# A change to a kernel

A Trainium2 kernel in Tile. Each change is traced through the code before it is run; then its result is given, and at the end why.

## The inputs

From the reference program:

~~~python
D_MODEL = 1024
BATCH = 1
SEQ = 1024
DEPTH = 1
DEC_BATCH = 1
DEC_SEQ = 64
PAST_LEN = 512
CHUNK = 64
N_META = 16
HEAD_DIM = 64
D_ATT = D_MODEL // 2
D_CONV = D_MODEL - D_ATT
N_HEADS = D_ATT // HEAD_DIM
N_KV = 2
GROUP = N_HEADS // N_KV
KV_DIM = N_KV * HEAD_DIM
WINDOW = 128
BAND_CHUNKS = -(-WINDOW // CHUNK) + 1
CONV_W = 31
RMS_EPS = 1e-6
LN_EPS = 1e-5
ATTN_SCALE = HEAD_DIM ** -0.5
SPLIT_IDX = [D_ATT, D_ATT + KV_DIM, D_ATT + 2 * KV_DIM, 2 * D_ATT + 2 * KV_DIM,
             2 * D_ATT + 2 * KV_DIM + 2 * D_CONV]
D_IN = 2 * D_ATT + 2 * KV_DIM + 3 * D_CONV
kernel_name = "hymba_swa_sink_conformer_conv_stream_step"
_drawn_inputs = setup_inputs
def setup_inputs(seed: int = 0) -> dict:
    key = jax.random.key(seed)
    ks = jax.random.split(key, 18)
    rows = min(WINDOW, PAST_LEN)
    f32 = jnp.float32
    nrm = lambda k, shp: jax.random.normal(k, shp, f32)
    return {
        "x_prompt": nrm(ks[0], (BATCH, SEQ, D_MODEL)),
        "x_sample": nrm(ks[1], (DEC_BATCH, DEC_SEQ, D_MODEL)),
        "cache_k": nrm(ks[2], (DEPTH, DEC_BATCH, rows, N_KV, HEAD_DIM)),
        "cache_v": nrm(ks[3], (DEPTH, DEC_BATCH, rows, N_KV, HEAD_DIM)),
        "state_conv": 0.5 * nrm(ks[4], (DEPTH, DEC_BATCH, CONV_W - 1, D_CONV)),
        "meta_tokens": nrm(ks[5], (N_META, D_MODEL)),
        "g_pre": 1.0 + 0.05 * nrm(ks[6], (DEPTH, D_MODEL)),
        "w_in": nrm(ks[7], (DEPTH, D_MODEL, D_IN)) * D_MODEL ** -0.5,
        "sinks": 0.5 * nrm(ks[8], (DEPTH, N_HEADS)),
        "g_att": 1.0 + 0.05 * nrm(ks[9], (DEPTH, D_ATT)),
        "conv_w": nrm(ks[10], (DEPTH, CONV_W, D_CONV)) * CONV_W ** -0.5,
        "ln_g": 1.0 + 0.05 * nrm(ks[11], (DEPTH, D_CONV)),
        "ln_b": 0.02 * nrm(ks[12], (DEPTH, D_CONV)),
        "w_pw": nrm(ks[13], (DEPTH, D_CONV, D_CONV)) * D_CONV ** -0.5,
        "g_conv": 1.0 + 0.05 * nrm(ks[14], (DEPTH, D_CONV)),
        "w_out": nrm(ks[15], (DEPTH, D_ATT + D_CONV, D_MODEL)) * (D_ATT + D_CONV) ** -0.5,
        "g_post": 1.0 + 0.05 * nrm(ks[16], (DEPTH, D_MODEL)),
    }
def setup_inputs(seed=0):
    import zlib
    import numpy as np
    out = dict(_drawn_inputs(seed))
    spreads = {}
    factors = {'sinks': 8.0, 'ln_b': 5.586}
    for name, (base, spread) in spreads.items():
        noise = np.random.default_rng([zlib.crc32(name.encode()), seed]).standard_normal(out[name].shape)
        drawn = base * np.exp(spread * noise) if base else spread * noise
        out[name] = __import__('jax').numpy.asarray(drawn.astype(out[name].dtype))
    for name, factor in factors.items():
        out[name] = (out[name] * factor).astype(out[name].dtype)
    return out
~~~

## The kernel

This version passes the check below. Parts that the changes do not touch are left out, as marked.

~~~python
from contextlib import ExitStack, contextmanager
import numpy as np
import concourse.bass as bass
import concourse.tile as tile
from concourse import mybir
from concourse.masks import make_identity
from concourse._compat import with_exitstack
F32 = mybir.dt.float32
F32R = mybir.dt.float32r
AF = mybir.ActivationFunctionType
ALU = mybir.AluOpType
P = 128
D = 1024
SEQ = 1024
DEC = 64
META = 16
NTOK = SEQ + DEC + META
NQ = SEQ + DEC
KT = D // P
HD = 64
NH = 8
W = 31
LEFT = W - 1
UW = LEFT + SEQ + LEFT + DEC
HW = UW - LEFT
SOFF = SEQ + LEFT
CH = ((0, 384), (384, 768), (768, NTOK))
LNC = ((0, 280), (280, 560), (560, 840), (840, HW))
LNR = ((0, 384), (384, 768), (768, HW))
NCHUNK = SEQ // HD
MB = META + 2
PB = MB + 2 * HD
NKEY = 3 * HD + MB
RMS_EPS = 1e-6
LN_EPS = 1e-5
QT, AT, BT, GAT, GBT = 0, 4, 8, 12, 16
KM, VM = 20, 21
PW = 22
WORDER = [AT, BT, AT + 1, BT + 1, KM, AT + 2, BT + 2, VM, AT + 3, BT + 3] + [
    QT, QT + 1, QT + 2, QT + 3, GBT, GBT + 1, GBT + 2, GAT, GAT + 1, GBT + 3, GAT + 2, GAT + 3, PW, PW + 1]
@with_exitstack
def layer_kernel(ctx: ExitStack, tc: tile.TileContext, x, x_fm, w_in, w_pw, w_out, vec, g_post,
# ... lines 43 to 46 left out
    def prio(p):
        old = tc.cur_priority
        tc.cur_priority = p
        yield
        tc.cur_priority = old
    keep = tc.keep_in_program_order
    pinned = [True]
    class Engine:
        def __init__(self, engine):
            self.engine = engine
        def __getattr__(self, name):
            op = getattr(self.engine, name)
            def call(*a, **k):
                ins = op(*a, **k)
                return keep(ins) if pinned[0] else ins
            return call
    act, dve, pool = Engine(nc.scalar), Engine(nc.vector), Engine(nc.gpsimd)
    def mm(*a, **k):
        return tc.keep_in_program_order(nc.tensor.matmul(*a, **k))
    def tp(*a, **k):
        return tc.keep_in_program_order(nc.tensor.transpose(*a, **k))
    const = ctx.enter_context(tc.tile_pool(name="const", bufs=1))
    bigp = ctx.enter_context(tc.tile_pool(name="bigp", bufs=1))
    wp = ctx.enter_context(tc.tile_pool(name="wp", bufs=2))
    m4 = ctx.enter_context(tc.tile_pool(name="m4", bufs=2))
    sm = ctx.enter_context(tc.tile_pool(name="sm", bufs=2))
    psum = ctx.enter_context(tc.tile_pool(name="psum", bufs=1, space=bass.MemoryType.PSUM))
    def ps_tile(tag, bufs, name):
        return psum.tile([P, 512], F32, tag=tag, bufs=bufs, name=name)
    def chunks(ap):
        return ap.rearrange("p (c q) -> p c q", q=HD)
    def mm_ps(name):
        return ps_tile("mm", 3, name)
    def qtile(name, shape, dt=F32):
        return sm.tile(list(shape), dt, tag="qb", bufs=1, name=name)
    def any_ps(i, name):
        return ps_tile(*(("mm", 3), ("s", 2), ("pt", 2))[i % 3], name)
    def slot(tag, name, shape=(P, 1152), dt=F32):
        return m4.tile(list(shape), dt, tag=tag, bufs=4 if tag == "B" else 2, name=name)
    URG = -100000
    ident = const.tile([P, P], F32, name="ident")
    make_identity(nc, ident)
    ones_m = const.tile([P, P], F32, name="ones_m")
    dve.memset(ones_m, 1.0 / 512.0)
    small = const.tile([P, 21], F32, name="small")
# ... lines 92 to 96 left out
    vt = const.tile([P, 28 + 4 * W], F32, name="vec_t")
    bias = const.tile([P, 2, 4, NKEY], F32, name="bias")
    vE = const.tile([P, P], F32, name="vE")
    vO = const.tile([P, P], F32, name="vO")
    vtok = sm.tile([P, 9, P], F32, tag="vT", bufs=1, name="vtok")
    H = const.tile([P, 4, HW], F32, name="H")
# ... lines 103 to 107 left out
    def conv_w(i, j):
        return vt[:, 28 + i * W + j:29 + i * W + j]
# ... lines 110 to 112 left out
    def load_raw(p, parts=((0, KT),)):
        if p < len(WORDER) and (p not in raws or parts[0][0]):
            m = WORDER[p]
            src = w_in[m] if m < PW else w_pw[m - PW]
            if not parts[0][0]:
                raws[p] = wp.tile([P, KT, P], F32, tag="wraw", bufs=2, name=f"wraw{m}") if p != 2 else None
            for a, b in parts:
                if p == 2:
                    dst = halves[a] = sm.tile([P, 4, P], F32, tag="asq", bufs=2, name=f"wraw{m}_{a}")
                else:
                    dst = raws[p][:, a:b]
                nc.sync.dma_start(dst, src[:, a * P:b * P].rearrange("p (k c) -> p k c", c=P))
    def split_w(p, on_dve=False, dst=None, a=0, b=KT):
        hi_w(p, on_dve, dst, a, b)
        lo_w(p, a, b)
    def hi_w(p, on_dve=False, dst=None, a=0, b=KT):
        m = WORDER[p]
        load_raw(p)
        if not a:
            pre[m] = dst or (wp.tile([P, KT, P], F32R, tag="whi", name=f"whi{m}"),
                             wp.tile([P, KT, P], F32R, tag="wlo", name=f"wlo{m}"))
        raw, hi = halves[a] if p == 2 else raws[p][:, a:b], pre[m][0][:, a:b]
        if on_dve:
            dve.tensor_copy(hi, raw)
        else:
            act.activation(hi, raw, AF.Copy)
    def lo_w(p, a=0, b=KT):
        hi, lo = (t[:, a:b] for t in pre[WORDER[p]])
        raw = halves[a] if p == 2 else raws[p][:, a:b]
        dve.tensor_tensor(out=lo, in0=raw, in1=hi.bitcast(F32), op=ALU.subtract)
    def ahead(mi, n):
        p = WORDER.index(mi)
        if n == 0:
            load_raw(p + 2)
        if n == (0 if AT <= mi < BT else 2 if BT <= mi < GAT else 1):
            split_w(p + 1)
    KG = ((0, 3), (3, 6), (6, KT))
    xT = [bigp.tile([P, KT, 2, b - a], F32R, tag=f"big{n}", name=f"xT{n}") for n, (a, b) in enumerate(CH)]
# ... lines 151 to 155 left out
    xk = sm.tile([P, 1008], F32, tag="kT", bufs=1, name="xk")
    xs = sm.tile([P, 672], F32, tag="sq", bufs=1, name="xs")
    Hflat = H.rearrange("p a b -> p (a b)")
    def width(n):
        return CH[n][1] - CH[n][0]
    def load_x(n, g, parts=None):
        w = width(n)
        a, b = KG[g]
        if (n, g) not in xg:
            t = slot(("T", "P", "B")[g], f"x{n}_{g}") if n < 2 else (xk, vtok.rearrange("p t c -> p (t c)"), xs)[g]
            xg[n, g] = t[:, :(b - a) * w].rearrange("p (k t) -> p k t", t=w)
        o = KT * CH[n][0]
        for c, d in parts or ((a, b),):
            keep(nc.sync.dma_start(xg[n, g][:, c - a:d - a], x_fm[:, o + c * w:o + d * w].rearrange("p (k t) -> p k t", t=w)))
    def x_tiles(n):
        w = width(n)
        return [(j, o, min(P, w - o)) for j, o in enumerate(range(0, w, P))]
    def load_rows(n, *tiles):
        for j in tiles:
            _, o, w = x_tiles(n)[j]
            s = len(rows) % 4
            t = rows[n, j] = Hflat[:w, s * D:(s + 1) * D]
            keep(nc.sync.dma_start(t, x[CH[n][0] + o:CH[n][0] + o + w]))
    def square_rows(n, j):
        if j == 0:
            rx[n] = sm.tile([P, 4], F32, tag="rln", bufs=2, name=f"rx{n}")
            pool.memset(rx[n], 1.0)
        t = rows[n, j]
        w = t.shape[0]
        out = xT[2].rearrange("p k s t -> p (k s t)")[:w, :D]
        act.activation(out, t, AF.Square, accum_out=rx[n][:w, j:j + 1])
    def stat_x(n):
        r = rx[n]
        dve.tensor_scalar(out=r[:, :3], in0=r[:, :3], scalar1=1.0 / D, scalar2=RMS_EPS, op0=ALU.mult, op1=ALU.add)
        pool.tensor_tensor(out=r[:, :3], in0=r[:, :3], in1=mhalf.broadcast_to([P, 3]), op=ALU.pow)
    def split_x(n, k):
        hi_x(n, k)
        lo_x(n, k)
    def hi_x(n, k):
        src = xg[n, k // 3][:, k % 3]
        hi = xT[n][:, k, 0, :]
        act.activation(hi, src, AF.Copy, scale=g_pre[:, k:k + 1])
    def lo_x(n, k):
        src = xg[n, k // 3][:, k % 3]
        hi, lo = xT[n][:, k, 0, :], xT[n][:, k, 1, :]
        dve.scalar_tensor_tensor(out=lo, in0=src, scalar=g_pre[:, k:k + 1], in1=hi.bitcast(F32),
                                 op0=ALU.mult, op1=ALU.subtract)
    def rstd_of(dst, ss, r, n):
        dve.tensor_scalar(out=ss[:r, 0:1], in0=ss[:r, 0:1], scalar1=1.0 / n, scalar2=RMS_EPS,
                                op0=ALU.mult, op1=ALU.add)
        pool.tensor_tensor(out=dst[:r], in0=ss[:r, 0:1], in1=mhalf[:r], op=ALU.pow)
    def renorm(k):
        xf = xg[0, k // 3][:, k % 3]
        dve.scalar_tensor_tensor(out=xf, in0=xf, scalar=g_pre[:, k:k + 1], in1=rbc[0], op0=ALU.mult, op1=ALU.mult)
    def resplit(g):
        a, b = KG[g]
        xf = xg[0, g]
        hi, lo = xT[0][:, a:b, 0, :], xT[0][:, a:b, 1, :]
        act.activation(hi, xf, AF.Copy)
        dve.tensor_tensor(out=lo, in0=xf, in1=hi.bitcast(F32), op=ALU.subtract)
    def diag_x(n):
        r = rx[n]
        diag[n] = sm.tile([P, 384], F32, tag="gate", bufs=7, name=f"xd{n}")
        for j, o, w in x_tiles(n):
            dve.tensor_scalar(out=diag[n][:, o:o + w], in0=ident[:, :w], scalar1=r[:, j:j + 1],
                              scalar2=512.0, op0=ALU.mult, op1=ALU.mult)
    def bcast_x(n):
        w = width(n)
        ps = ps_tile("pt", 2, f"xr{n}")
        mm(ps[:, :w], lhsT=ones_m, rhs=diag[n][:, :w], start=True, stop=True)
        rbc[n] = ps[:, :w]
        if n == 0:
            rbc[n] = sm.tile([P, 384], F32, tag="gate", bufs=7, name="rbc")
            act.activation(rbc[n], ps[:, :w], AF.Copy)
    def scale_x(n, g):
        a, b = KG[g]
        dve.tensor_tensor(out=xg[n, g], in0=xg[n, g],
                          in1=rbc[n].unsqueeze(1).broadcast_to([P, b - a, width(n)]), op=ALU.mult)
    KS = [(k, s) for k in range(KT) for s in range(3)]
    SK = [(k, s) for k in range(KT) for s in range(2)] + [(k, 2) for k in range(KT)]
    HK = [(k, s) for k in range(KT) for s in (0, 2, 1)]
    def unit(mi, n, done, seq=None, ps=None):
        c0, c1 = CH[n]
        if mi not in (KM, VM) and not (AT <= mi < GAT):
            c1 = min(c1, NQ)
        wd = c1 - c0
        box = []
        first = seq is not None
        seq = seq or (KS if n else SK)
        def step(k, s):
            def go():
                if not box:
                    box.append(ps_tile(*ps, f"g{mi}_{n}") if ps else mm_ps(f"g{mi}_{n}"))
                    if not first:
                        ahead(mi, n)
                hi, lo = pre[mi]
                lw, part = ((hi, 0), (hi, 1), (lo, 0))[s]
                mm(box[0][:, :wd], lhsT=lw[:, k, :], rhs=xT[n][:, k, part, :wd],
                   start=((k, s) == seq[0]), stop=((k, s) == seq[-1]))
                if (k, s) == seq[-1]:
                    with prio(URG):
                        done(box[0], n, c0, c1)
            return go
        return [step(k, s) for k, s in seq]
    queue = []
    taps = []
    pace = [9.2, 0]
    def tick():
        if taps:
            pace[1] += 1
            if pace[1] >= pace[0]:
                pace[1] -= pace[0]
                f, j = taps.pop(0)
                f(j)
    def fill(k):
        for _ in range(min(k, len(queue))):
            queue.pop(0)()
            tick()
    def drain():
        fill(len(queue))
    def ucols(c0, c1):
        out = []
        for a, b, off in ((0, SEQ, LEFT), (SEQ, NQ, 2 * LEFT), (NQ, NTOK, LEFT - NTOK)):
            s, e = max(c0, a), min(c1, b)
            if s < e:
                out.append((s, e, s + off))
        return out
    us = {}
    late = []
    def ab_units(i, seqs=(None,) * 3, bps=(("s", 2),) * 3):
        out = []
        pas = {}
        sgs = {}
        def start():
            us[i] = u = slot("B", f"u{i}")
            dve.memset(u[:, 0:LEFT - META], 0.0)
            nc.sync.dma_start(u[:, LEFT + SEQ:LEFT + SEQ + LEFT], stateT[:, i, :])
        def done_a(ps, n, c0, c1):
            if n == 0:
                start()
            pas[n] = ps
            if n in sgs:
                glu(sgs[n], n, c0, c1)
        def done_b(pb, n, c0, c1):
            if n or i > 1:
                sg = new_sg(n)
                act.activation(sg[:, :c1 - c0], pb[:, :c1 - c0], AF.Sigmoid)
                sgs[n] = sg
                if n in pas:
                    glu(sg, n, c0, c1)
                return
            box = []
            def first():
                sg = new_sg(n)
                box.append(sg)
                dve.tensor_tensor(out=sg, in0=pb[:, :384], in1=rbc[0], op=ALU.mult)
                act.activation(sg, sg, AF.Sigmoid)
            def second():
                dve.tensor_tensor(out=box[0], in0=box[0], in1=rbc[0], op=ALU.mult)
                glu(box[0], n, c0, c1)
            late.extend((first, second))
        def new_sg(n):
            return sm.tile([P, 384], F32, tag="gate", bufs=7, name=f"sg{i}_{n}")
        def glu(sg, n, c0, c1):
            u = us[i]
            for s, e, o in ucols(c0, c1):
                dve.tensor_tensor(out=u[:, o:o + e - s], in0=pas[n][:, s - c0:e - c0],
                                        in1=sg[:, s - c0:e - c0], op=ALU.mult)
            if n == 2:
                conv(i)
        for n in range(3):
            out.append((unit(AT + i, n, done_a, seqs[n]), unit(BT + i, n, done_b, seqs[n], bps[n])))
        return out
    def conv_outs(i):
        u = us[i]
        ps = ps_tile("pt", 2, f"uo{i}")
        tp(ps[:LEFT, 0:P], u[:, SEQ:SEQ + LEFT], ident)
        tp(ps[:LEFT, P:2 * P], u[:, UW - LEFT:UW], ident)
        so = sm.tile([P, 2 * P], F32, tag="gate", bufs=7, name=f"uso{i}")
        act.activation(so[:LEFT], ps[:LEFT, :2 * P], AF.Copy)
        nc.sync.dma_start(nc_p[:, i * P:(i + 1) * P], so[:LEFT, 0:P])
        nc.sync.dma_start(nc_s[:, i * P:(i + 1) * P], so[:LEFT, P:2 * P])
    def conv(i):
        u = us[i]
        h = H[:, i, :]
        def tap(j):
            if j == 0:
                keep(dve.tensor_scalar(out=h, in0=u[:, 0:HW], scalar1=conv_w(i, 0), scalar2=None,
                                             op0=ALU.mult))
            else:
                keep(dve.scalar_tensor_tensor(out=h, in0=u[:, j:j + HW], scalar=conv_w(i, j), in1=h,
                                                    op0=ALU.mult, op1=ALU.add))
        taps.extend([(tap, j) for j in range(W)])
    def gtile(name):
        return sm.tile([P, 384], F32, tag="gate", bufs=7, name=name)
    rln = {}
    def ln_pre(n):
        a, b = LNR[n]
        hc = H[:, :, a:b]
        t = sqc[:, a:b]
        dve.tensor_tensor(out=t, in0=hc[:, 0], in1=hc[:, 1], op=ALU.add)
        dve.tensor_tensor(out=t, in0=t, in1=hc[:, 2], op=ALU.add)
        dve.tensor_tensor(out=t, in0=t, in1=hc[:, 3], op=ALU.add)
    def ln_mean(n):
# ... lines 360 to 372 left out
    def ln_tiles(n):
        a, b = LNR[n]
        return [(j, o, min(P, b - a - o)) for j, o in enumerate(range(0, b - a, P))]
    def ln_var(n):
        a, b = LNR[n]
        ps = mm_ps(f"var{n}")
        r = rln[n] = sm.tile([P, 4], F32, tag="rln", bufs=2, name=f"rln{n}")
        dve.memset(r, 1.0)
        for j, o, w in ln_tiles(n):
            mm(ps[:w, 2 * j:2 * j + 2], lhsT=sqc[:, a + o:a + o + w], rhs=ones_m[:, 0:2], start=True, stop=True)
        for j, o, w in ln_tiles(n):
            dve.tensor_scalar(out=r[:w, j:j + 1], in0=ps[:w, 2 * j:2 * j + 1], scalar1=LN_EPS,
                                    scalar2=None, op0=ALU.add)
        nt = len(ln_tiles(n))
        pool.tensor_tensor(out=r[:, :nt], in0=r[:, :nt], in1=mhalf.broadcast_to([P, nt]), op=ALU.pow)
    def ln_diag(n):
        a, b = LNR[n]
        d = sqc[:, a:b]
        for j, o, wt in ln_tiles(n):
            dve.tensor_scalar(out=d[:, o:o + wt], in0=ident[:, :wt], scalar1=rln[n][:, j:j + 1],
                                    scalar2=512.0, op0=ALU.mult, op1=ALU.mult)
    def ln_scale(n):
        a, b = LNR[n]
        w = b - a
        hc = H[:, :, a:b]
        ps = mm_ps(f"rstd{n}")
        mm(ps[:, :w], lhsT=ones_m, rhs=sqc[:, a:b], start=True, stop=True)
        dve.tensor_tensor(out=hc, in0=hc, in1=ps[:, :w].unsqueeze(1).broadcast_to([P, 4, w]),
                                op=ALU.mult)
    def silu(n):
        a, b = LNC[n]
        for i in range(4):
            act.activation(H[:, i, a:b], H[:, i, a:b], AF.Silu, scale=ln_g[:, i:i + 1], bias=ln_b[:, i:i + 1])
    def split_z(n):
        a, b = LNC[n]
        w = b - a
        hc = H[:, :, a:b]
        zh = slot("T", f"zh{n}", (P, 4, 280), F32R)
        zl = slot("P", f"zl{n}", (P, 4, 280), F32R)
        dve.tensor_copy(zh[:, :, :w], hc)
        dve.tensor_tensor(out=zl[:, :, :w], in0=hc, in1=zh[:, :, :w].bitcast(F32), op=ALU.subtract)
        zs[n] = zh, zl
    def pointwise(n, m, wpw):
# ... lines 416 to 418 left out
        hi, lo = wpw[m // 2]
# ... lines 420 to 425 left out
        with prio(URG):
# ... lines 427 to 429 left out
            else:
                t = sm.tile([P, 384], F32, tag="gate", bufs=7, name=f"csq{n}_{m}")
                act.activation(t[:, :w], ps[:, :w], AF.Square)
                pool.tensor_tensor(out=sqc[:, a:b], in0=sqc[:, a:b], in1=t[:, :w], op=ALU.add)
    def row_rstd(src, r, dst, name, ps):
        for o in range(0, P, r):
            mm(ps[o:o + r, 0:2], lhsT=src, rhs=ones_m[:, 0:2], start=True, stop=True)
        r = P
        t = sm.tile([P, 1], F32, tag="rr", bufs=2, name=name + "t")
        dve.tensor_scalar(out=t[:r], in0=ps[:r, 0:1], scalar1=RMS_EPS, scalar2=None,
                                op0=ALU.add)
        pool.tensor_tensor(out=dst[:r], in0=t[:r], in1=mhalf[:r], op=ALU.pow)
# ... lines 442 to 444 left out
    def split_keys():
        kx = sm.tile([P, 2, 4 * PB + NKEY], F32R, tag="sq", bufs=1, name="kx")
        ky = sm.tile([P, 2, 2 * HD + 4 * PB], F32R, tag="kT", bufs=1, name="ky")
        meta = kTb[:, NQ:NTOK]
        half = 4 * 2 * HD
        def pairs(t, a, lo, hi):
            return t[:, a:a + 4 * PB].rearrange("p (b w) -> p b w", w=PB)[:, :, lo:hi]
        for t, o, a, more in ((kx, 0, 0, ((4 * PB, kc), (4 * PB + 2 * HD, meta), (4 * PB + 2 * HD + MB, kTb[:, SEQ:NQ]))),
                              (ky, half, 2 * HD, ((0, kTb[:, half - 2 * HD:half]),))):
            hi, lo = t[:, 0], t[:, 1]
            todo = [(kTb[:, o:o + half].rearrange("p (b w) -> p b w", w=2 * HD),
                     *(pairs(u, a, MB, PB) for u in (hi, lo))),
                    (meta.unsqueeze(1).broadcast_to([P, 4, META]), *(pairs(u, a, 0, META) for u in (hi, lo)))]
            todo += [(src, *(u[:, c:c + src.shape[1]] for u in (hi, lo))) for c, src in more]
            for src, h, l in todo:
                act.activation(h, src, AF.Copy)
                dve.tensor_tensor(out=l, in0=src, in1=h.bitcast(F32), op=ALU.subtract)
            for u in (hi, lo):
                pool.tensor_copy(pairs(u, a, META, MB), zero.unsqueeze(1).broadcast_to([P, 4, 2]))
                if t is kx:
                    c = 4 * PB + 2 * HD + META
                    pool.tensor_copy(u[:, c:c + 2], zero.broadcast_to([P, 2]))
        return kx, ky
    def window(c):
        if c == NCHUNK:
            return kxy[0], 4 * PB, 0
        if c < 2:
            return kxy[0], 0, HD * (2 - c)
        o = PB * ((c - 2) // 2) + HD * (c % 2)
        return (kxy[0], o + MB, 0) if c < 8 else (kxy[1], o - 3 * PB, 0)
    def att_prep(c):
        qs = kqs[c] = sm.tile([P, 2, 4, HD], F32R, tag="qs", bufs=2, name=f"qs{c}")
        act.activation(qs[:, 0], qb[:, c], AF.Copy)
        dve.tensor_tensor(out=qs[:, 1], in0=qb[:, c], in1=qs[:, 0].bitcast(F32), op=ALU.subtract)
    def att_scores(c):
        kt, k0, lo = window(c)
        qs = kqs.pop(c)
        sps = [ps_tile("s", 2, f"s{c}_{g}") for g in range(2)]
        for j in range(2):
            for n, (kp, qp) in enumerate(((0, 0), (0, 1), (1, 0))):
                for g in range(2):
                    gs = slice(g * HD, (g + 1) * HD)
                    mm(sps[g][:, j * 256 + lo:j * 256 + NKEY],
                       lhsT=qs[gs, qp, 2 * j:2 * j + 2, :].rearrange("p t q -> p (t q)"),
                       rhs=kt[gs, kp, k0:k0 + NKEY - lo], start=n == 0, stop=n == 2)
        T = slot("T", f"T{c}", (P, 4, NKEY))
        st = sm.tile([P, 12], F32, tag="st", bufs=2, name=f"st{c}")
        att[c] = lo, T
        for j in range(2):
            for g in range(2):
                i = 2 * g + j
                keep(dve.tensor_tensor_reduce(
                    out=T[:, i, lo:], in0=sps[g][:, j * 256 + lo:j * 256 + NKEY],
                    in1=bias[:, c % 2, i, lo:], scale=-0.125, scalar=3.0e38, op0=ALU.add, op1=ALU.min,
                    accum_out=st[:, i:i + 1]))
        def exps():
            for i in (0, 2, 1, 3):
                act.activation(T[:, i, lo:], T[:, i, lo:], AF.Exp, scale=-1.0,
                               bias=st[:, i:i + 1], accum_out=st[:, 4 + i:5 + i])
        def norm():
            keep(dve.reciprocal(st[:, 8:12], st[:, 4:8]))
            for i in range(4):
                act.activation(T[:, i, lo:], T[:, i, lo:], AF.Copy, scale=st[:, 8 + i:9 + i])
        return exps, norm
    avs = {}
    def att_v(c):
        if c % 2 == 0:
            nc.sync.dma_start(vE[MB:MB + HD], vtok[:HD, c // 2])
            avs[c] = [(NKEY, vE)]
            if c:
                avs[c].insert(0, (2 * HD, vcache if c == NCHUNK else vtok[:, c // 2 - 1]))
        else:
            if c > 1:
                nc.sync.dma_start(vO[:HD], vtok[HD:, c // 2 - 1])
            avs[c] = [(HD + MB, vO if c > 1 else vE), (NKEY, vtok[:, c // 2])]
    def att_transpose(c):
        lo, T = att[c]
        pt = slot("P", f"PT{c}", (P, 2, 512))
        att[c] = []
        for n, (end, v) in enumerate(avs.pop(c)):
            k = end - lo
            ps = ps_tile("pt", 2, f"p{'ab'[n]}{c}")
            for i in range(4):
                tp(ps[:k, i * P:(i + 1) * P], T[:, i, lo:end], ident)
            if n == 0 or c == NCHUNK or c < 8:
                act.activation(pt[:k, n, :], ps[:k, :], AF.Copy)
            else:
                dve.tensor_copy(pt[:k, n, :], ps[:k, :])
            att[c].append((k, v, pt[:, n]))
            lo = end
    def att_values(c):
        sample = c == NCHUNK
        av = ps_tile("av", 1, f"av{c}")
        last = len(att[c]) - 1
        for n, (k, v, pt) in enumerate(att[c]):
            for g in range(2):
                mm(av[g * HD:(g + 1) * HD, :256], lhsT=v[:k, g * HD:(g + 1) * HD],
                   rhs=pt[:k, g * 256:(g + 1) * 256], start=n == 0, stop=n == last)
        av4 = av[:, :256].rearrange("p (t q) -> p t q", t=4)
        act.activation(qb[:, c], av4, AF.Copy)
        Tt = c // 2
        if Tt not in asq:
            asq[Tt] = sm.tile([P, 4, P], F32, tag="asq", bufs=2, name=f"asq{Tt}")
        o = (c % 2) * HD
        act.activation(asq[Tt][:, :, o:o + HD], qb[:, c], AF.Square)
        if c % 2 or sample:
            w = HD if sample else P
            s = asq[Tt]
            pool.tensor_tensor(out=s[:, 0:2, :w], in0=s[:, 0:2, :w], in1=s[:, 2:4, :w], op=ALU.add)
            pool.tensor_tensor(out=s[:, 0, :w], in0=s[:, 0, :w], in1=s[:, 1, :w], op=ALU.add)
    def att_stats(Tt):
        w = HD if Tt == 8 else P
        row_rstd(asq[Tt][:, 0, :w], w, ra[:, Tt:Tt + 1], f"ra{Tt}", mm_ps(f"ra{Tt}"))
    warm_ps = ps_tile("av", 1, "warm_ps")
    for _ in range(11):
        mm(warm_ps[:, :P], lhsT=ident, rhs=ident, start=True, stop=True)
    keep(nc.sync.dma_start(vt, vec))
    h1, h2 = (0, 4), (4, KT)
    load_x(0, 0, [(0, 1)])
    load_raw(0, [h1])
    load_raw(1, [h1])
    load_x(0, 0, [(1, 3)])
    load_x(0, 1, [(3, 5)])
    load_raw(0, [h2])
    load_raw(1, [h2])
    load_x(0, 1, [(5, 6)])
    load_x(0, 2)
    load_raw(2, [h1, h2])
    load_rows(1, 0, 1, 2)
    wq = qtile("wq", (P, 4, KT, P), F32R)
    FIRST = ([(k, s) for k in range(3) for s in range(2)] + [(k, 2) for k in range(3)]
             + [(k, s) for k in range(3, 6) for s in range(2)] + [(3, 2)]
             + [(k, s) for k in range(6, 8) for s in range(2)] + [(k, 2) for k in range(4, 8)])
    (a0, b0), (a1, b1) = ([list(u) for u in zip(*ab_units(0, (FIRST, HK, HK), (("s", 2), ("av", 1), ("s", 2))))],
                          [list(u) for u in zip(*ab_units(1, (HK, HK, HK)))])
    def run(*units, at={}):
        for i, fs in enumerate(zip(*units)):
            for f in at.get(i, ()):
                f()
            for f in fs:
                f()
                tick()
    def call(f, *a, **k):
        return lambda: f(*a, **k)
    def by(u, m):
        return [lambda fs=u[i:i + m]: [f() for f in fs] for i in range(0, len(u), m)]
    S, N, L, H_, L_ = split_x, scale_x, call, hi_x, lo_x
    Q = square_rows
    HW_, LW = hi_w, lo_w
    hi_x(0, 0)
    hi_w(0, b=4)
    hi_w(1, True, b=4)
    lo_x(0, 0)
    run(a0[0], b0[0], at={
        0: [L(S, 0, 1), L(S, 0, 2), L(LW, 0, b=4), L(LW, 1, b=4)],
        6: [L(S, 0, 3), L(S, 0, 4), L(HW_, 0, a=4), L(HW_, 1, True, a=4), L(S, 0, 5)],
        9: [L(S, 0, 6), L(S, 0, 7), L(LW, 0, a=4), L(LW, 1, a=4), L(load_raw, 3, [h1, h2])]
        + [L(load_x, 1, g) for g in range(3)] + [L(load_rows, 0, 0)],
        16: [L(split_w, 2, dst=(wq[:, 0], wq[:, 1]), b=4), L(split_w, 2, a=4)]})
    run(a1[0], at={
        0: [L(Q, 1, 0), L(Q, 1, 1), L(split_w, 3, dst=(wq[:, 2], wq[:, 3]), b=4), L(split_w, 3, a=4), L(Q, 1, 2), L(load_rows, 0, 1, 2)] + [L(load_x, 2, g) for g in range(3)]
        + [L(load_rows, 2, 0)],
        18: [L(stat_x, 1)]})
    run(b1[0], at={
        0: [L(diag_x, 1)],
        12: [L(bcast_x, 1), L(N, 1, 0)] + [L(H_, 1, k) for k in range(3)],
        18: [L(L_, 1, k) for k in range(3)] + [L(Q, 0, 0), L(load_rows, 2, 1), L(N, 1, 1), L(Q, 0, 1), L(load_rows, 2, 2)]})
    load_raw(4)
    load_raw(5)
    run(by(a0[1], 3), by(b0[1], 3), at={
        0: [L(H_, 1, 3), L(H_, 1, 4), L(H_, 1, 5), L(L_, 1, 3), L(L_, 1, 4), L(Q, 0, 2)],
        2: [L(stat_x, 0), L(L_, 1, 5), L(N, 1, 2), L(H_, 1, 6), L(H_, 1, 7)],
        4: [L(L_, 1, 6), L(diag_x, 0), L(L_, 1, 7)],
        6: [L(bcast_x, 0)], 7: [L(lambda: late[0]()), L(lambda: late[2]())]})
    late[1]()
    late[3]()
    run(b1[1], at={2: [L(Q, 2, 0), L(Q, 2, 1), L(Q, 2, 2)], 8: [L(stat_x, 2)]})
    run(a1[1], at={
        0: [L(diag_x, 2)],
        2: [L(bcast_x, 2), L(N, 2, 0)] + [L(H_, 2, k) for k in range(3)],
        4: [L(L_, 2, k) for k in range(3)] + [L(N, 2, 1)],
        8: [L(S, 2, k) for k in range(3, 6)] + [L(N, 2, 2)],
        16: [L(S, 2, k) for k in range(6, 8)]})
    run(by(a0[2], 3), by(b0[2], 3), at={
        0: [L(renorm, k) for k in range(3)], 2: [L(resplit, 0)] + [L(renorm, k) for k in range(3, 6)],
        4: [L(resplit, 1)] + [L(renorm, k) for k in range(6, 8)], 6: [L(resplit, 2)]})
    run(a1[2])
    run(b1[2], at={0: [L(split_w, 4)]})
    qb = qtile("qb", (P, NCHUNK + 1, 4, HD))
    keep(nc.sync.dma_start(bias, bias_in))
    for i, o in enumerate((2 * HD, HD)):
        dve.tensor_scalar(out=bias[:, i, :, o + META:o + META + 1], in0=snk.unsqueeze(2), scalar1=8.0,
                                scalar2=None, op0=ALU.mult)
    pool.memset(vE, 0.0)
    pool.memset(vO, 0.0)
    kc = sm.tile([P, P], F32, tag="asq", bufs=2, name="kc")
    keep(nc.sync.dma_start(kc, cache_kT))
    vcache = sm.tile([P, P], F32, tag="gate", bufs=7, name="vcache")
    keep(nc.sync.dma_start(vcache, cache_v))
    keep(nc.sync.dma_start(nk_s[0:64], cache_k[64:128]))
    keep(nc.sync.dma_start(nv_s[0:64], cache_v[64:128]))
    def add_ab(i):
        pace[0] = 9.4
        for ua, ub in ab_units(i):
            queue.extend(ua + ub)
    def add_kv(mi, dst):
        pace[0] = 9.4
        for n in range(3):
            queue.extend(unit(mi, n, lambda ps, n, c0, c1: act.activation(
                dst[:, c0:c1], ps[:, :c1 - c0], AF.Copy)))
    def add_q(t):
        for n in range(3):
            queue.extend(unit(QT + t, n, lambda ps, n, c0, c1: act.activation(
                qb[:, c0 // HD:c1 // HD, t, :], chunks(ps[:, :c1 - c0]), AF.Copy)))
    gbs = {}
    def add_gb(t):
        def done(ps, n, c0, c1):
            if n == 0:
                gbs[t] = slot("B", f"gb{t}")
                pool.memset(gbs[t][:, SEQ:SOFF], 0.0)
            for s, e, o in ((c0, min(c1, SEQ), c0), (max(c0, SEQ), c1, SOFF)):
                if s < e:
                    act.activation(gbs[t][:, o:o + e - s], ps[:, s - c0:e - c0], AF.Copy)
        for n in range(3):
            queue.extend(unit(GBT + t, n, done))
    gas = []
    dve.tensor_scalar(out=g_ac[:, 0:4], in0=g_ac[:, 0:4], scalar1=0.5, scalar2=None, op0=ALU.mult)
    def gate_att(ready):
        for g in [g for g in gas if all(c in ready for c in range(g[2] // HD, g[3] // HD))]:
            gas.remove(g)
            t, n, c0, c1, gt = g
            dst = qb[:, c0 // HD:c1 // HD, t, :]
            pool.tensor_tensor(out=dst, in0=dst, in1=chunks(gt[:, :c1 - c0]), op=ALU.mult)
    def add_ga(t):
        def done(ps, n, c0, c1):
            gt = sm.tile([P, 384], F32, tag="gate", bufs=7, name=f"ga{t}_{n}")
            gt = gt[:, :c1 - c0]
            act.activation(gt, ps[:, :c1 - c0], AF.Tanh, scale=0.5)
            dve.scalar_tensor_tensor(out=gt, in0=gt, scalar=1.0, in1=ps[:, :c1 - c0], op0=ALU.add, op1=ALU.mult)
            gas.append((t, n, c0, c1, gt))
        for n in range(3):
            queue.extend(unit(GAT + t, n, done))
# ... lines 687 to 696 left out
    add_kv(VM, vfm)
    fill(60)
    conv_outs(2)
    drain()
    add_ab(3)
    fill(24)
    kxy = split_keys()
    for g in range(3):
        ps = ps_tile("pt", 2, f"vt{g}")
        for j in range(3):
            T = 3 * g + j
            r = P if T < 8 else NTOK - 8 * P
            tp(ps[:r, j * P:(j + 1) * P], vfm[:, T * P:T * P + r], ident)
        m = 3 if g < 2 else 2
        act.activation(vtok[:, 3 * g:3 * g + m], ps[:, :m * P].rearrange("p (t c) -> p t c", c=P), AF.Copy)
        if g == 2:
            act.activation(vtok[:r, 8], ps[:r, 2 * P:3 * P], AF.Copy)
    act.activation(vE[:META], vtok[HD:HD + META, 8], AF.Copy)
    act.activation(vO[HD:HD + META], vtok[HD:HD + META, 8], AF.Copy)
    ops_ = ps_tile("pt", 2, "ops")
    tp(ops_[:, 0:P], kTb[:, SEQ - P:SEQ], ident)
    tp(ops_[:HD, P:2 * P], kTb[:, SEQ:NQ], ident)
    so = slot("P", "kvo", (P, 2 * P))
    act.activation(so[:, 0:P], ops_[:, 0:P], AF.Copy)
    act.activation(so[:HD, P:], ops_[:HD, P:2 * P], AF.Copy)
    nc.sync.dma_start(nk_p, so[:, 0:P])
    nc.sync.dma_start(nk_s[64:128], so[:HD, P:])
    nc.sync.dma_start(nv_p, vtok[:, 7])
    nc.sync.dma_start(nv_s[64:128], vtok[:HD, 8])
    drain()
    pace[0] = 9.4
    for t in range(4):
        add_q(t)
    fill(60)
    conv_outs(3)
    drain()
    for add, t in ((add_gb, 0), (add_gb, 1), (add_gb, 2), (add_ga, 0), (add_ga, 1), (add_gb, 3),
                   (add_ga, 2), (add_ga, 3)):
        add(t)
    order = [NCHUNK] + list(range(NCHUNK))
    pace[0] = 10.0
    fill(8)
    att_prep(order[0])
    att_v(order[0])
    fill(16)
    L0, GATE, REST = 11, (9, 11, 12, 14, 16), 72
    for i in range(max(len(order) + 2, L0 + 7)):
        left = len(order) + 1 - i
        quota = (max(24, -(-(len(queue) - REST) // left)) if i else 48) if left > 0 else 26
        n = i - L0
        if i == 2:
            pace[0] = 7.5
        if i < len(order):
            exps, norm = att_scores(order[i])
        if 2 < i <= len(order) + 1:
            att_values(order[i - 2])
        if 1 < i < len(order):
            att_v(order[i])
        if i == len(order) + 1:
            split_w(len(WORDER) - 1, on_dve=True, dst=[sm.tile([P, KT, P], F32R, tag=t, bufs=1, name=f"w1{t}")
                                          for t in ("kT", "vT")])
        if i + 1 < len(order):
            att_prep(order[i + 1])
        fill((32 if i == 1 else 4) if left > 0 else 0)
        if 0 < i <= len(order):
            att_transpose(order[i - 1])
        if i < len(order):
            exps()
        if i in GATE:
            gate_att(order[:i - 1])
        fill(8 if left > 0 else 4)
        if n == 0:
            while taps:
                f, j = taps.pop(0)
                f(j)
            sqc = sm.tile([P, HW], F32, tag="sq", bufs=1, name="sqc")
        for step, at in ((ln_pre, (0,1,3)), (ln_diag, (2, 4, 6))):
            if n in at:
                step(at.index(n))
        if i < len(order):
            norm()
        fill(8 if left > 0 else 4)
        if i == 1:
            att_values(order[0])
# ... lines 781 to 790 left out
    def gb_silu(i):
        act.activation(gbs[i][:, :HW], gbs[i][:, :HW], AF.Silu)
    WO = [4, 5, 6, 7, 0, 1, 2, 3]
# ... lines 794 to 796 left out
    def wo_parts(i):
        if 3 * (i // 3) == i:
            n = min(3, KT - i)
            wo[i] = bigp.tile([P, n, 2, D], F32R, tag=f"big{i // 3}", name=f"wo{i}")
        k = WO[i]
        t = wo[3 * (i // 3)]
        wos[k] = (t[:, i % 3, 0, :], t[:, i % 3, 1, :])
    def wo_load(i):
        m = 2 if i in (2, 5) else 1
        wraws[i] = [wp.tile([P, D], F32, tag="wraw", bufs=2, name=f"woraw{i}") if m == 1 else
                    sm.tile([P, D // 2], F32, tag="qs", bufs=2, name=f"woraw{i}_{h}") for h in range(m)]
        for h, raw in enumerate(wraws[i]):
            nc.sync.dma_start(raw, w_out[WO[i], :, h * D // m:(h + 1) * D // m])
    def wo_hi(i):
        k = WO[i]
        wo_parts(i)
        m = len(wraws[i])
        for h, raw in enumerate(wraws[i]):
            hi = wos[k][0][:, h * D // m:(h + 1) * D // m]
            act.activation(hi, raw, AF.Copy, scale=g_ac[:, k:k + 1])
    def wo_lo(i):
        k = WO[i]
        m = len(wraws[i])
        for h, raw in enumerate(wraws[i]):
            hi, lo = (t[:, h * D // m:(h + 1) * D // m] for t in wos[k])
            dve.scalar_tensor_tensor(out=lo, in0=raw, scalar=g_ac[:, k:k + 1],
                                     in1=hi.bitcast(F32), op0=ALU.mult, op1=ALU.subtract)
        if i + 3 < KT:
            wo_load(i + 3)
# ... lines 826 to 839 left out
    def merge_hi(T):
        mh = wp.tile([P, KT, P], F32R, tag="whi", name=f"mh{T}")
        ml = wp.tile([P, KT, P], F32R, tag="wlo", name=f"ml{T}") if T < 8 else mh[:, :, HD:]
        mrg[T] = mh, ml
        for src, d, dl in merge_views(T):
            act.activation(d, src, AF.Copy)
    def merge_lo(T):
        for src, d, dl in merge_views(T):
            dve.tensor_tensor(out=dl, in0=src, in1=d.bitcast(F32), op=ALU.subtract)
    rcs = set()
    def rc_rstd(T):
        if T in rcs:
            return
        rcs.add(T)
        r = P if T < 8 else HD
        h0 = T * P if T < 8 else SOFF
        row_rstd(sqc[:, h0:h0 + r], r, rc[:, T:T + 1], f"rc{T}", ps_tile("av", 1, f"rc{T}"))
# ... lines 857 to 888 left out
    def parts(T, mh, ml, half):
        steps = ((P, ml, 0), (P, mh, 1), (P, mh, 0)) if T < 8 else ((HD, mh, 1), (P, mh, 0))
        out = [(k, m, lw, wos[k][i]) for k in range(4 * half, 4 * half + 4) for m, lw, i in steps]
        out.insert(0, out.pop(len(steps) - 1))
        return [u + (i == 0, i == len(out) - 1) for i, u in enumerate(out)]
    ny = 0
    for T in (0, 1, 8, 2, 3, 4, 5, 6, 7):
        t0 = T * P
        r = P if T < 8 else HD
        if T not in mrg:
# ... lines 899 to 904 left out
        junk = sm.tile([P, 512], F32, tag="asq", bufs=2, name=f"yj{T}")
        ss = sm.tile([P, 6], F32, tag="yss", bufs=3, name=f"yss{T}")
# ... lines 907 to 935 left out
        dst = y_p[t0:t0 + r] if T < 8 else y_s
# ... lines 937 to 941 left out
_OUTS = [(1024, 1024), (64, 1024), (128, 128), (128, 128), (30, 512),
         (128, 128), (128, 128), (30, 512)]
_SHAPES = [(1, 1024, 1024), (1, 64, 1024), (1, 1, 128, 2, 64), (1, 1, 128, 2, 64),
           (1, 1, 30, 512), (1, 1, 128, 2, 64), (1, 1, 128, 2, 64), (1, 1, 30, 512)]
def _head_cols(base):
    return [np.r_[base + 64 * t:base + 64 * t + 64, base + 64 * (t + 4):base + 64 * (t + 4) + 64]
            for t in range(4)]
def _plain_cols(base, n):
    return [np.arange(base + 128 * i, base + 128 * (i + 1)) for i in range(n)]
# ... lines 951 to 976 left out
    st = f["state_conv"][0, 0].reshape(30, 4, 128).transpose(2, 1, 0)
# ... lines 978 to 983 left out
_IN_NAMES = ["x", "x_fm", "w_in", "w_pw", "w_out", "vec", "g_post", "bias", "cache_kT", "cache_k",
             "cache_v", "stateT"]
def kernel(**inputs):
# ... lines 987 to 990 left out
    for name, a in zip(_IN_NAMES, _layout(inputs)):
        a = np.ascontiguousarray(a)
        arrays[f"in_{name}_dram"] = a
        args.append(nc.dram_tensor(f"in_{name}_dram", a.shape, mybir.dt.from_np(a.dtype),
                                   kind="ExternalInput").ap())
    for i, shape in enumerate(_OUTS):
        args.append(nc.dram_tensor(f"out_{i}_dram", shape, F32, kind="ExternalOutput").ap())
# ... lines 998 to 1002 left out
~~~

## The check

Each version is built for the chip and then run in the instruction-level simulator with its race detector on. The run must end, and the outputs must be finite and agree with the reference within bounds. A version can fail by a data race, a semaphore race, a deadlock, NaN or inf, wrong values, a read of memory that it has not written, or a refusal by the build. The simulator fills memory that was never written with NaN and refuses most reads of bytes that still belong to an earlier tile. Tile gives a tile its slot at its first write; tiles of one tag take their slots in the order in which the code first writes them, while other ready work may be reordered; a deadlock over slots is found when the kernel is built.

## Change 1, to the kernel above

~~~diff
--- before.py
+++ after.py
@@ -51,19 +51,36 @@
         tc.cur_priority = old
     keep = tc.keep_in_program_order
     pinned = [True]
+    given = dict(pe=0.0, dve=0.0, act=0.0)
+    def columns(ap):
+        n = 1
+        for m in ap.shape[1:]:
+            n *= m
+        return n
     class Engine:
-        def __init__(self, engine):
+        def __init__(self, engine, name=None, each=0, column=0):
             self.engine = engine
+            self.name, self.each, self.column = name, each, column
         def __getattr__(self, name):
             op = getattr(self.engine, name)
             def call(*a, **k):
                 ins = op(*a, **k)
+                if self.name:
+                    n = columns(k["out"] if "out" in k else a[0])
+                    given[self.name] = max(given[self.name], given["pe"]) + self.each * (1 + ("accum_out" in k)) + self.column * n
                 return keep(ins) if pinned[0] else ins
             return call
-    act, dve, pool = Engine(nc.scalar), Engine(nc.vector), Engine(nc.gpsimd)
-    def mm(*a, **k):
-        return tc.keep_in_program_order(nc.tensor.matmul(*a, **k))
+    act, dve, pool = Engine(nc.scalar, "act", 200, 0.82), Engine(nc.vector, "dve", 60, 1.18), Engine(nc.gpsimd)
+    def freer():
+        return "act" if given["act"] < (given["pe"] + LATE if taps else given["dve"]) else "dve"
+    def mm(out, lhsT, rhs, **k):
+        n = columns(rhs) * (4 if rhs.dtype == F32 else 1) / 2.4
+        if lhsT.shape[0] == HD or out.shape[0] == HD:
+            n /= 2
+        given["pe"] += max(14 + n, 55 if lhsT.shape[0] == HD else 109)
+        return tc.keep_in_program_order(nc.tensor.matmul(out, lhsT=lhsT, rhs=rhs, **k))
     def tp(*a, **k):
+        given["pe"] += 109
         return tc.keep_in_program_order(nc.tensor.transpose(*a, **k))
     const = ctx.enter_context(tc.tile_pool(name="const", bufs=1))
     bigp = ctx.enter_context(tc.tile_pool(name="bigp", bufs=1))
@@ -139,6 +156,10 @@
     def lo_w(p, a=0, b=KT):
         hi, lo = (t[:, a:b] for t in pre[WORDER[p]])
         raw = halves[a] if p == 2 else raws[p][:, a:b]
+        if p > 3 and freer() == "act":
+            act.activation(lo, hi.bitcast(F32), AF.Copy, scale=-1.0)
+            pool.dma_start(out=lo, in_=raw, accum_op=ALU.add)
+            return
         dve.tensor_tensor(out=lo, in0=raw, in1=hi.bitcast(F32), op=ALU.subtract)
     def ahead(mi, n):
         p = WORDER.index(mi)
@@ -257,16 +278,15 @@
                         done(box[0], n, c0, c1)
             return go
         return [step(k, s) for k, s in seq]
+    FIRST = [(0, 0), (0, 1), (1, 0), (1, 1), (0, 2), (1, 2)] + [(k, s) for k in range(2, KT) for s in (0, 2, 1)]
+    SECOND = [(k, s) for m in (0, 4) for s in (0, 1, 2) for k in range(m, m + 4)]
     queue = []
     taps = []
-    pace = [9.2, 0]
+    AHEAD, LATE = 600, 2500
     def tick():
-        if taps:
-            pace[1] += 1
-            if pace[1] >= pace[0]:
-                pace[1] -= pace[0]
-                f, j = taps.pop(0)
-                f(j)
+        while taps and given["dve"] < given["pe"] + AHEAD:
+            f, j = taps.pop(0)
+            f(j)
     def fill(k):
         for _ in range(min(k, len(queue))):
             queue.pop(0)()
@@ -324,7 +344,7 @@
             if n == 2:
                 conv(i)
         for n in range(3):
-            out.append((unit(AT + i, n, done_a, seqs[n]), unit(BT + i, n, done_b, seqs[n], bps[n])))
+            out.append((unit(AT + i, n, done_a, seqs[n]), unit(BT + i, n, done_b, SECOND if seqs[n] is FIRST else seqs[n], bps[n])))
         return out
     def conv_outs(i):
         u = us[i]
@@ -480,6 +500,7 @@
         kt, k0, lo = window(c)
         qs = kqs.pop(c)
         sps = [ps_tile("s", 2, f"s{c}_{g}") for g in range(2)]
+        given["pe"] += 500
         for j in range(2):
             for n, (kp, qp) in enumerate(((0, 0), (0, 1), (1, 0))):
                 for g in range(2):
@@ -504,7 +525,11 @@
         def norm():
             keep(dve.reciprocal(st[:, 8:12], st[:, 4:8]))
             for i in range(4):
-                act.activation(T[:, i, lo:], T[:, i, lo:], AF.Copy, scale=st[:, 8 + i:9 + i])
+                if freer() == "act":
+                    act.activation(T[:, i, lo:], T[:, i, lo:], AF.Copy, scale=st[:, 8 + i:9 + i])
+                else:
+                    dve.tensor_scalar(out=T[:, i, lo:], in0=T[:, i, lo:], scalar1=st[:, 8 + i:9 + i],
+                                      scalar2=None, op0=ALU.mult)
         return exps, norm
     avs = {}
     def att_v(c):
@@ -526,7 +551,7 @@
             ps = ps_tile("pt", 2, f"p{'ab'[n]}{c}")
             for i in range(4):
                 tp(ps[:k, i * P:(i + 1) * P], T[:, i, lo:end], ident)
-            if n == 0 or c == NCHUNK or c < 8:
+            if freer() == "act":
                 act.activation(pt[:k, n, :], ps[:k, :], AF.Copy)
             else:
                 dve.tensor_copy(pt[:k, n, :], ps[:k, :])
@@ -562,19 +587,15 @@
     h1, h2 = (0, 4), (4, KT)
     load_x(0, 0, [(0, 1)])
     load_raw(0, [h1])
-    load_raw(1, [h1])
     load_x(0, 0, [(1, 3)])
     load_x(0, 1, [(3, 5)])
     load_raw(0, [h2])
-    load_raw(1, [h2])
     load_x(0, 1, [(5, 6)])
     load_x(0, 2)
+    load_raw(1, [h1, h2])
     load_raw(2, [h1, h2])
     load_rows(1, 0, 1, 2)
     wq = qtile("wq", (P, 4, KT, P), F32R)
-    FIRST = ([(k, s) for k in range(3) for s in range(2)] + [(k, 2) for k in range(3)]
-             + [(k, s) for k in range(3, 6) for s in range(2)] + [(3, 2)]
-             + [(k, s) for k in range(6, 8) for s in range(2)] + [(k, 2) for k in range(4, 8)])
     (a0, b0), (a1, b1) = ([list(u) for u in zip(*ab_units(0, (FIRST, HK, HK), (("s", 2), ("av", 1), ("s", 2))))],
                           [list(u) for u in zip(*ab_units(1, (HK, HK, HK)))])
     def run(*units, at={}):
@@ -590,46 +611,48 @@
         return [lambda fs=u[i:i + m]: [f() for f in fs] for i in range(0, len(u), m)]
     S, N, L, H_, L_ = split_x, scale_x, call, hi_x, lo_x
     Q = square_rows
-    HW_, LW = hi_w, lo_w
+    HW_, LW, R = hi_w, lo_w, renorm
     hi_x(0, 0)
     hi_w(0, b=4)
-    hi_w(1, True, b=4)
     lo_x(0, 0)
-    run(a0[0], b0[0], at={
-        0: [L(S, 0, 1), L(S, 0, 2), L(LW, 0, b=4), L(LW, 1, b=4)],
-        6: [L(S, 0, 3), L(S, 0, 4), L(HW_, 0, a=4), L(HW_, 1, True, a=4), L(S, 0, 5)],
-        9: [L(S, 0, 6), L(S, 0, 7), L(LW, 0, a=4), L(LW, 1, a=4), L(load_raw, 3, [h1, h2])]
+    hi_x(0, 1)
+    lo_x(0, 1)
+    lo_w(0, b=4)
+    run(a0[0], at={
+        2: [L(S, 0, 2), L(S, 0, 3), L(S, 0, 4)],
+        6: [L(HW_, 0, a=4), L(LW, 0, a=4), L(S, 0, 5), L(S, 0, 6), L(S, 0, 7)],
+        12: [L(HW_, 1, b=4), L(LW, 1, b=4), L(HW_, 1, a=4), L(LW, 1, a=4)]})
+    run(b0[0], at={
+        0: [L(split_w, 2, dst=(wq[:, 0], wq[:, 1]), b=4), L(split_w, 2, a=4), L(load_raw, 3, [h1, h2])]
         + [L(load_x, 1, g) for g in range(3)] + [L(load_rows, 0, 0)],
-        16: [L(split_w, 2, dst=(wq[:, 0], wq[:, 1]), b=4), L(split_w, 2, a=4)]})
+        12: [L(Q, 1, 0), L(Q, 1, 1)]})
     run(a1[0], at={
-        0: [L(Q, 1, 0), L(Q, 1, 1), L(split_w, 3, dst=(wq[:, 2], wq[:, 3]), b=4), L(split_w, 3, a=4), L(Q, 1, 2), L(load_rows, 0, 1, 2)] + [L(load_x, 2, g) for g in range(3)]
-        + [L(load_rows, 2, 0)],
-        18: [L(stat_x, 1)]})
+        0: [L(Q, 1, 2), L(load_rows, 0, 1, 2)] + [L(load_x, 2, g) for g in range(3)] + [L(load_rows, 2, 0)],
+        6: [L(split_w, 3, dst=(wq[:, 2], wq[:, 3]), b=4), L(split_w, 3, a=4), L(stat_x, 1)]})
     run(b1[0], at={
         0: [L(diag_x, 1)],
-        12: [L(bcast_x, 1), L(N, 1, 0)] + [L(H_, 1, k) for k in range(3)],
-        18: [L(L_, 1, k) for k in range(3)] + [L(Q, 0, 0), L(load_rows, 2, 1), L(N, 1, 1), L(Q, 0, 1), L(load_rows, 2, 2)]})
+        6: [L(bcast_x, 1), L(N, 1, 0)] + [L(H_, 1, k) for k in range(3)],
+        18: [L(L_, 1, k) for k in range(3)] + [L(Q, 0, 0), L(load_rows, 2, 1), L(N, 1, 1)]})
     load_raw(4)
     load_raw(5)
     run(by(a0[1], 3), by(b0[1], 3), at={
-        0: [L(H_, 1, 3), L(H_, 1, 4), L(H_, 1, 5), L(L_, 1, 3), L(L_, 1, 4), L(Q, 0, 2)],
-        2: [L(stat_x, 0), L(L_, 1, 5), L(N, 1, 2), L(H_, 1, 6), L(H_, 1, 7)],
+        0: [L(H_, 1, 3), L(H_, 1, 4), L(H_, 1, 5), L(L_, 1, 3), L(L_, 1, 4), L(Q, 0, 1), L(load_rows, 2, 2), L(Q, 0, 2)],
+        2: [L(L_, 1, 5), L(stat_x, 0), L(N, 1, 2), L(H_, 1, 6), L(H_, 1, 7)],
         4: [L(L_, 1, 6), L(diag_x, 0), L(L_, 1, 7)],
-        6: [L(bcast_x, 0)], 7: [L(lambda: late[0]()), L(lambda: late[2]())]})
+        6: [L(bcast_x, 0), L(Q, 2, 0)], 7: [L(lambda: late[0]()), L(lambda: late[2]())]})
     late[1]()
     late[3]()
-    run(b1[1], at={2: [L(Q, 2, 0), L(Q, 2, 1), L(Q, 2, 2)], 8: [L(stat_x, 2)]})
+    run(b1[1], at={0: [L(Q, 2, 1), L(Q, 2, 2)], 4: [L(R, 0), L(R, 1), L(stat_x, 2)], 8: [L(R, 2), L(R, 3)],
+                   16: [L(diag_x, 2), L(R, 4), L(R, 5)]})
     run(a1[1], at={
-        0: [L(diag_x, 2)],
         2: [L(bcast_x, 2), L(N, 2, 0)] + [L(H_, 2, k) for k in range(3)],
         4: [L(L_, 2, k) for k in range(3)] + [L(N, 2, 1)],
         8: [L(S, 2, k) for k in range(3, 6)] + [L(N, 2, 2)],
         16: [L(S, 2, k) for k in range(6, 8)]})
     run(by(a0[2], 3), by(b0[2], 3), at={
-        0: [L(renorm, k) for k in range(3)], 2: [L(resplit, 0)] + [L(renorm, k) for k in range(3, 6)],
-        4: [L(resplit, 1)] + [L(renorm, k) for k in range(6, 8)], 6: [L(resplit, 2)]})
-    run(a1[2])
-    run(b1[2], at={0: [L(split_w, 4)]})
+        0: [L(R, 6), L(R, 7)] + [L(resplit, g) for g in range(3)]})
+    run(a1[2], at={0: [L(split_w, 4)]})
+    run(b1[2])
     qb = qtile("qb", (P, NCHUNK + 1, 4, HD))
     keep(nc.sync.dma_start(bias, bias_in))
     for i, o in enumerate((2 * HD, HD)):
@@ -644,11 +667,9 @@
     keep(nc.sync.dma_start(nk_s[0:64], cache_k[64:128]))
     keep(nc.sync.dma_start(nv_s[0:64], cache_v[64:128]))
     def add_ab(i):
-        pace[0] = 9.4
         for ua, ub in ab_units(i):
             queue.extend(ua + ub)
     def add_kv(mi, dst):
-        pace[0] = 9.4
         for n in range(3):
             queue.extend(unit(mi, n, lambda ps, n, c0, c1: act.activation(
                 dst[:, c0:c1], ps[:, :c1 - c0], AF.Copy)))
@@ -724,7 +745,6 @@
     nc.sync.dma_start(nv_p, vtok[:, 7])
     nc.sync.dma_start(nv_s[64:128], vtok[:HD, 8])
     drain()
-    pace[0] = 9.4
     for t in range(4):
         add_q(t)
     fill(60)
@@ -734,18 +754,19 @@
                    (add_ga, 2), (add_ga, 3)):
         add(t)
     order = [NCHUNK] + list(range(NCHUNK))
-    pace[0] = 10.0
     fill(8)
     att_prep(order[0])
     att_v(order[0])
-    fill(16)
-    L0, GATE, REST = 11, (9, 11, 12, 14, 16), 72
-    for i in range(max(len(order) + 2, L0 + 7)):
+    fill(24)
+    L0, GATE, REST = 99, (9, 11, 12, 14, 16), 72
+    i = -1
+    while (i := i + 1) < max(len(order) + 2, L0 + 7 if L0 < 99 else 0):
         left = len(order) + 1 - i
+        print("it",i,len(taps),len(queue),{k:int(v) for k,v in given.items()},L0)
+        if L0 == 99 and i >= 9 and (i == 12 or len(taps) < 2):
+            L0 = i
         quota = (max(24, -(-(len(queue) - REST) // left)) if i else 48) if left > 0 else 26
         n = i - L0
-        if i == 2:
-            pace[0] = 7.5
         if i < len(order):
             exps, norm = att_scores(order[i])
         if 2 < i <= len(order) + 1:
~~~

### Trace

1. Hunks, in order.
 - Engine wrapper, `mm`, `tp`: a Python cost tally `given`, and `freer()`. `mm` now takes named `lhsT`/`rhs`.
 - `lo_w`: for `p > 3` an ACT write of `-hi` followed by an accumulating DMA from Pool. Tags `wraw`, `wlo`.
 - `FIRST`, `SECOND`: matmul orders. `tick`: taps paced by `given`.
 - `ab_units`: B units use `SECOND` where A uses `FIRST`.
 - `att_scores`: tally only. `norm` and `att_transpose`: ACT or DVE chosen by `freer()`.
 - Prologue: load and split order, with `renorm` moved earlier.
 - Loop: `L0` chosen at run of the builder, a `print`, `pace` gone.

2. Do the names exist when called? `freer` reads `taps` and `LATE`, both assigned before the first `lo_w` with `p > 3`. `FIRST` is now defined after `unit` and before `ab_units` is called. `columns` takes `k["out"]` or `a[0]`, and each printed `dve`/`act` call supplies one. Printed `mm` calls all pass `lhsT=` and `rhs=`. The call inside `pointwise` is not visible, nor is any hidden use of `pace`.

3. Does each order cover 24 pairs? `FIRST` has 6 plus 6*3 = 24. `SECOND` has 2*3*4 = 24. `start` and `stop` come from `seq[0]` and `seq[-1]`, so one group has one start and one stop.

4. Is every operand of `a0[0]` written before it is read?
 - Before the run: x k=0,1 (hi, lo) and weight 0 k=0..3 (hi, lo). Steps 0 to 5 use only k=0,1.
 - At 2: x k=2,3,4. At 6: weight 0 k=4..7 and x k=5,6,7. Step 6 is (2,0), step 12 is (4,0), step 23 is (7,1). All are covered.
 - `b0[0]` reads `pre[BT]`, split at step 12 of `a0[0]`. `a1[0]` reads p=2, split at `b0[0]` step 0. `b1[0]` reads p=3, split at `a1[0]` step 6, loaded in `b0[0]`.
 - `load_raw(1, [h1, h2])` allocates once and loads both halves.

5. Row slots in `Hflat`, `s = len(rows) % 4`: (1,0..2) take 0,1,2; (0,0) takes 3; (0,1),(0,2) take 0,1; (2,0) takes 2; (2,1) takes 3; (2,2) takes 0. Could (2,2) overwrite (0,1) before its square? The list is `L(Q, 0, 1), L(load_rows, 2, 2), L(Q, 0, 2)`, so the square comes first. (2,1) follows `Q(0,0)`. (0,1) and (0,2) follow `Q(1,0)`, `Q(1,1)` from `b0[0]` step 12. (2,0) follows `Q(1,2)`.

6. Squares use `xT[2]` as scratch. The last, `Q(2,2)`, is at `b1[1]` step 0, and the first real write `H_(2,0)` is at `a1[1]` step 2. `stat_x(2)` at 4 precedes `diag_x(2)` at 16 and `bcast_x(2)` afterwards. `rx2` takes the `rln` slot of `rx1`, whose last reader `diag_x(1)` is earlier.

7. Does the early `renorm` damage a value? It changes `xg[0]`, not `xT[0]`; `rbc[0]` is written at step 6 of the preceding block. `resplit` overwrites `xT[0]` only after all four n=0 units were issued. For n=1, `HK` by threes reaches k=6 at step 6, while `L_(1,6)` is at 4. Nothing is read stale.

8. Tag `B`: `u0` is now first written before `x1_2`, because `a0[0]` ends before `load_x(1, g)`. With four slots `x0_2, u0, x1_2, u1` fit; later `u2` and `u3` need two frees. The x tiles are dead by then, and allocation comes from a free pool. If slots went strictly round, `u3` would want `u0`, needing 31 taps and `conv_outs(0)`; step 9 shows the tap count is roughly there too.

9. Could `gb` tiles starve because taps were emitted too late? A tap costs 60 + 1.18*1118 = 1379 ns of tally. From conv(0) to the attention loop PE gains about 48*154 + 72*167 + 144*167 + 72*170 + 144*167 + 288*165 + 32*174, about 134 us. Other DVE work is about 8 us, since `freer` keeps lo parts on ACT. That gives about 92 taps; `gb0` needs 31, `gb1` 62. Inside the loop PE gains about 7.8 us a trip and DVE other work is about 2.5 us, so near 3.8 taps a trip: the remaining 32 end near trip 9. `gb3` starts 352 matmuls into the loop, near trip 12, where the forced `L0` drains taps. `gb3` therefore has some margin, though the margin rests on estimates.

10. `sqc` shares tag `sq`, one slot, with `kx`. `ln_pre(0)` at n=0 writes it first. `window` reads `kx` for c=16 and c<8, so the last is `order[8]`, trip 8. `L0` is at least 9 by `i >= 9`. The last bound is `L0 + 7` = 19 at `L0 = 12`, and n=6 is reached at trip 18. Hidden n-keyed steps are partly unseen.

11. The new DMA. `act.activation(lo, hi.bitcast(F32), AF.Copy, scale=-1.0)`, then `pool.dma_start(out=lo, in_=raw, accum_op=ALU.add)`. The Trainium skill's DMA page allows accumulation and casts only from GpSimd, and says a float32r destination always casts. Both conditions point to Pool, which issues this. It does not say whether one DMA may do both. The sum raw - hi is the intended lo. The page also warns that an accumulate beside another access of the same bytes loses writes: ACT's write to `lo` is an earlier engine write, and Tile orders the DMA after it by RAW/WAW tracking; matmul readers wait on the DMA. `raw` keeps its `wraw` slot until the DMA is done. Only one DMA names each byte.

12. `norm` on DVE: `tensor_scalar` in place with a [P,1] fp32 scalar from `st`, both in SBUF. `att_transpose` on DVE is a PSUM-to-SBUF `tensor_copy` with one PSUM input, legal by the PSUM page. Both write only the slices that ACT would write, and Tile derives the waits from the engine actually used.

13. PSUM: a0[0] and a1[0] hold two `mm` banks and b0[0], b1[0] hold both `s` banks until `late` runs; a0[1] takes the third `mm`, b0[1] takes `av`, `bcast_x` takes `pt`. Serial issue of a0[0] then b0[0] adds no live bank.

14. Weighing. No printed line reads unwritten bytes or reverses a dependency. The riskiest new access is the accumulating DMA into `lo` (a build refusal over dtype would come first), closed by Pool being the issuer for both features. Second is a slot cycle should taps or the moved `L0` fall behind, closed by the forced drain at trip 12. The forecast is that the check is met.

Verdict before the run: it passes the check (chance of passing: 71 in 100).

### Result

The version passed the check.

## Why change 1 passed

A near version deadlocked:

~~~text
DeadlockException: Deadlock detected!
Tile wraw22_3069 (needed by I-3070, InstDMACopy from kernel.py::141) is waiting for a slot of tag 'wraw' of pool 'wp' (bufs=2); all of that tag's slots are held by wraw14_2501, wraw15_2767.
Tile gb3_2855 (needed by I-2856, InstMemset from kernel.py::67) is waiting for a slot of tag 'B' of pool 'm4' (bufs=4); all of that tag's slots are held by gb0_1687, gb1_1836, gb2_2051, u3_1069.
If the tiles on a line above must be live at the same time, raise bufs= for their tag or give some of them another tag.
  line 1019, in kernel: with tile.TileContext(nc) as tc:
~~~

From that version to this one:

~~~diff
--- before.py
+++ after.py
@@ -73,5 +73,5 @@
     act, dve, pool = Engine(nc.scalar, "act", 200, 0.82), Engine(nc.vector, "dve", 60, 1.18), Engine(nc.gpsimd)
     def freer():
-        return "dve" if given["dve"] < given["act"] else "act"
+        return "act" if given["act"] < (given["pe"] + LATE if taps else given["dve"]) else "dve"
     def mm(out, lhsT, rhs, **k):
         n = columns(rhs) * (4 if rhs.dtype == F32 else 1) / 2.4
@@ -283,5 +283,5 @@
     queue = []
     taps = []
-    AHEAD = 600
+    AHEAD, LATE = 600, 2500
     def tick():
         while taps and given["dve"] < given["pe"] + AHEAD:
~~~

The riskiest place is tag `B`: four slots hold `u0` to `u3`, and `gb0` to `gb3` follow. `gb3` needs every `u` released, so the last of 4*31 = 124 taps must precede `gb3`'s first write, `pool.memset(gbs[t][:, SEQ:SOFF], 0.0)`. Behind that memset come pinned ACT copies, and DVE work that reads ACT results, such as `dve.reciprocal` after `exps`, waits in turn. A `conv(3)` tap emitted later on the in-order DVE closes a cycle.

`tick` emits a tap only while `given["dve"] < given["pe"] + AHEAD`, so other DVE work delays taps. The kept line is `given["pe"] + LATE if taps else given["dve"]`: while taps remain, ACT takes the optional work until its tally is 2500 past PE's.

The near version differs only there: it gave DVE that work whenever DVE's tally was below ACT's. Its message has `gb3_2855` waiting with `u3_1069` still holding a slot. `wraw22` waiting on `wraw14` and `wraw15` is likely a consequence, since `ahead` emits their splits after `gb3`'s first write. Which instructions form the cycle is not printed. The rule comes from the check's text and the message: first writes of a tag follow code order, and a tile waits while all of its tag's slots are held. How many taps remained is not shown.

On a chip. No chip run of this version is shown, and a pass in the simulator leaves that open.

The trace in hindsight. Step 9 decided it: taps must be emitted before the DVE work that waits behind `gb3`'s first write, and `freer` keeping work on ACT allows that.

Step 14, "closed by the forced drain at trip 12", is false: the near version has the same `i == 12` drain and deadlocked. The drain comes in mid-trip, after `fill` calls, so `gb3`'s first write may already stand before it; the lines that use `quota` are left out, so the exact place is not shown. `freer` with `LATE` closes it.

Step 9's "72*170" should be 72*167, as VM has widths 384, 384, 336; the sum is about 133 us with either figure, not 134.

Steps 8 and 9 rest on tally estimates; quota use and the KM and first add_ab calls are left out. The pass settles that slots suffice, and that the accumulating DMA into `lo` is accepted if `freer` chose ACT for any split, which is not printed; it does not show a margin.

To carry over. When a change paces in-order work by a cost tally, check that the last reader of each old tile is emitted before the first write of the tile that needs its slot, and ask which other choices feed that tally. A drain placed after that write does not protect it if work ahead of the drain on the readers' in-order engine waits behind that write.
